# A change to a kernel

A Trainium2 kernel in raw Bass. Each change is traced through the code before it is run; then its result is given, and at the end why.

## The inputs

From the reference program:

~~~python
D_MODEL = 1024
BATCH = 1
SEQ = 256
DEPTH = 1
GRID_W = 64
CTX_LEN = 256
HEAD_DIM = 64
ROPE_THETA = 10000.0
NORM_EPS = 1e-6
Q_BLOCK = 128
DIFF_HEADS = 4
DIFF_V_DIM = 2 * HEAD_DIM
DIFF_WIDTH = DIFF_HEADS * DIFF_V_DIM
GQA_Q_HEADS = 8
GQA_KV_HEADS = 2
GQA_GROUP = GQA_Q_HEADS // GQA_KV_HEADS
GQA_WIDTH = GQA_Q_HEADS * HEAD_DIM
MIX_WIDTH = DIFF_WIDTH + GQA_WIDTH
GQA_KV_WIDTH = GQA_KV_HEADS * HEAD_DIM
IN_COLS = 3 * DIFF_WIDTH + GQA_WIDTH + 2 * GQA_KV_WIDTH
_IN_SPLITS = (DIFF_WIDTH, 2 * DIFF_WIDTH, 3 * DIFF_WIDTH,
              3 * DIFF_WIDTH + GQA_WIDTH, 3 * DIFF_WIDTH + GQA_WIDTH + GQA_KV_WIDTH)
PEER_HEADS = 8
PEER_N_KEYS = 128
PEER_N_EXPERTS = PEER_N_KEYS * PEER_N_KEYS
PEER_QUERY_DIM = 256
PEER_HALF = PEER_QUERY_DIM // 2
PEER_TOPK = 16
PEER_CHUNK = 128
CONV_WIDTH = 512
CONV_K = 31
HGRN_HEADS = 4
HGRN_DK = 128
HGRN_DV = 128
HGRN_KW = HGRN_HEADS * HGRN_DK
HGRN_VW = HGRN_HEADS * HGRN_DV
CHUNK = 64
MEM_LEN = 256
XA_HEADS = 4
TOP_K = 2
def setup_inputs(seed=0):
    out = dict(first_inputs(seed))
    for name, value in second_inputs(seed + 1).items():
        if name != "x":
            out[name + "_2"] = value
    return out
def setup_inputs(seed=0):
    import zlib
    import numpy as np
    out = dict(_drawn_inputs(seed))
    spreads = {}
    factors = {'norm1_g': 5.014,
     'norm2_g': 5.535,
     'diff_lq1': 8.0,
     'diff_subln_g': 2.946,
     'gqa_q_norm_g': 8.0,
     'gqa_k_norm_g': 8.0,
     'norm_mix_g_2': 3.256,
     'conv_ln_g_2': 25.837,
     'conv_ln_b_2': 28.834,
     'hgrn_onorm_g_2': 7.222,
     'norm_xa_g_2': 8.0,
     'norm_mem_g_2': 4.026,
     'router_group_b_2': 64.0,
     'router_expert_b_2': 29.304,
     'final_norm_g_2': 7.861,
     'diff_lq2': 2.9,
     'conv_b_2': 8.0,
     'norm_ffn_g_2': 8.0,
     'router_group_w_2': 2.99,
     'router_expert_w_2': 2.887,
     'moe_w_gate_2': 2.777}
    for name, (base, spread) in spreads.items():
        noise = np.random.default_rng([zlib.crc32(name.encode()), seed]).standard_normal(out[name].shape)
        drawn = base * np.exp(spread * noise) if base else spread * noise
        out[name] = jnp.asarray(drawn.astype(out[name].dtype))
    for name, factor in factors.items():
        out[name] = (out[name] * factor).astype(out[name].dtype)
    return out
~~~

## The kernel

This version passes the check below. Parts that the changes do not touch are left out, as marked.

~~~python
import math
from contextlib import ExitStack
import numpy as np
import concourse.bass as bass
from concourse import mybir
F32 = mybir.dt.float32
F32R = mybir.dt.float32r
U32 = mybir.dt.uint32
I32 = mybir.dt.int32
ALU = mybir.AluOpType
ACT = mybir.ActivationFunctionType
AX = mybir.AxisListType.X
P = 128
D = 1024
KT = D // P
T = 256
TT = T // P
HD = 64
NH_DIFF = 4
EPS = 1e-6
LAMBDA_INIT = 0.8 - 0.6 * math.exp(-0.3 * 0)
UNIT = 1024
RING = 4
PH, PKEYS, PTOP = 8, 128, 16
# ... lines 25 to 30 left out
BLOCKS = 2 * PH * PTOP
STAGES = TT * PH
# ... lines 33 to 36 left out
EARLY = 8
FIRST_TILE, LAST_TILE, BOTH = (0,), (1,), (0, 1)
QUERIES = [(n, FIRST_TILE) for n in range(EARLY)] + [(8, BOTH), (9, BOTH), (6, LAST_TILE), (10, BOTH), (7, LAST_TILE), (11, BOTH),
# ... lines 40 to 117 left out
def base(name):
    return BASE[name]
def build(nc, t):
    ctx = ExitStack()
    with ctx:
# ... lines 123 to 128 left out
        def S(name):
            name = FAMILY.get(name, name)
            if name not in sems:
                sems[name] = ctx.enter_context(nc.semaphore(name))
            return sems[name]
        def three(ap, n):
            return ap.rearrange("p (a b) -> p a b", a=n)
        def wide(ap, n):
            return ap.unsqueeze(1).broadcast_to([P, n, ap.shape[1]])
        def each(ap, n):
            return ap.unsqueeze(2).broadcast_to([P, ap.shape[1], n])
# ... lines 140 to 142 left out
        X = sb("X", KT * T)
        H = sb("H", KT * T)
        ring = sb("ring", RING * 2 * UNIT)
        big = sb("big", P * T)
        misc = sb("misc", 2300 + 4096)
        small, work = misc[:, 0:2300], misc[:, 2300:6396]
        bank = [ctx.enter_context(nc.psum_tensor(f"bank{i}", [P, 512], F32)) for i in range(8)]
# ... lines 150 to 152 left out
        def v(name, i=0, n=1):
            a, _ = VEC[name]
            return vec[:, a + i:a + i + n]
        def area(start, cols):
            return big[:, start:start + cols]
        ident, ones, halves, swap = cst("ident"), cst("ones"), cst("halves"), cst("swap")
        Xv, Hv = three(X[:], KT), three(H[:], KT)
        mod3 = three(modT[:], 48)
# ... lines 161 to 187 left out
        early = [area(17408, UNIT), area(6528, UNIT), area(7552, UNIT), small[:, 700:1724], area(10240, UNIT), area(11264, UNIT),
                 area(14848, UNIT), area(15872, UNIT)]
# ... lines 190 to 194 left out
        mod_in = (misc[:, 252:2300], misc[:, 4348:6396])
# ... lines 196 to 217 left out
        digit_u, digit = three(small[:, 508:540].bitcast(U32), 2), three(small[:, 540:572], 2)
        sif, ids = three(small[:, 572:604], 2), three(small[:, 604:636], 2)
        rows_f = small[:, 636:652]
# ... lines 221 to 234 stand in the diff
        up = area(0, 4 * (CONV_K - 1 + T)).rearrange("p (c t) -> p c t", c=4)
        cv = area(1152, 1024).rearrange("p (c t) -> p c t", c=4)
        caT = three(area(2176, 1024), 4)
# ... lines 238 to 254 left out
        w_hi = [split_parts[:, a:a + UNIT] for a in (4096, 5120)]
        first_parts = [nc.alloc_sbuf_tensor_at(f"first{i}_parts", [P, cols], F32R, offset=place_of[where] + 4 * a).ap()
                       for i, (where, a, cols) in enumerate((("big", 17408, 2048), ("H", 0, 2048), ("big", 19456, 4096),
# ... lines 258 to 265 left out
        fg_mix = small[:, 660:668]
# ... lines 267 to 281 left out
        slot_at += [[H[:], work[:, 2048:4096]], [X[:], work[:, 0:2048]]]
# ... lines 283 to 365 left out
        def _(sp):
            def load_pair(n, src):
                s = n % RING
                sp.dma_start(ring[:, s * 2 * UNIT:(s + 1) * 2 * UNIT], src).then_inc(S(f"ring_full{s}"), 16)
# ... lines 370 to 410 left out
            sp.wait_ge(S(f"gathered{(BLOCKS - 1) % GATHERS}"), 16 * ((BLOCKS - 1) // GATHERS + 1))
# ... lines 412 to 414 left out
            for m in range(RING, PAIRS2):
# ... lines 416 to 424 left out
                if m == 32:
                    sp.dma_start(ffn_g, t["ffn_g"].broadcast_to([P, D])).then_inc(S("router_in"), 16)
# ... lines 427 to 462 left out
            sp.dma_start(fin_g, t["final_g"].broadcast_to([P, D])).then_inc(S("final_in"), 16)
# ... lines 464 to 482 left out
        def _(pool):
# ... lines 484 to 489 left out
            for b in range(BLOCKS):
                if b % PTOP == 0:
                    pool.wait_ge(S("rows_ready"), b // PTOP + 1)
                if b >= GATHERS:
                    pool.wait_ge(S("block_done"), b - GATHERS + 1)
# ... lines 495 to 497 left out
        def _(act):
            chain = [0]
            def link(ins):
                chain[0] += 1
                ins.then_inc(S("act_own"), 1)
                act.wait_ge(S("act_own"), chain[0])
# ... lines 504 to 511 left out
            act.activation(sq[:, :, T:2 * T], Xv, ACT.Square).then_inc(S("sq1_ready"), 1)
            act.wait_ge(S("ctx_in"), 16)
            act.activation(sq[:, :, 0:T], ctxT, ACT.Square).then_inc(S("sq1_ready"), 1)
            act.wait_ge(S("ss1_ready"), base("ss1_ready") + 1)
            act.wait_ge(S("eps_ready"), base("eps_ready") + 1)
            act.activation(rs1, bank[6][:], ACT.Sqrt, scale=1.0 / D, bias=eps).then_inc(S("std1_ready"), 1)
            for n in range(4):
                first_done(act, "mod", 4 * n + 3)
                act.activation(mod_rows[:, n * 512:(n + 1) * 512], bank[n][:], ACT.Copy).then_inc(S("mod_rows_taken"), 1)
            act.wait_ge(S("gs1_ready"), base("gs1_ready") + 1)
            for k in range(KT):
                act.wait_ge(S("normed1"), k + 1)
                act.activation(hAll[:, k, 0:T], hAll[:, k, 0:T], ACT.Identity, scale=gs_c[:, k:k + 1],
                               bias=mod3[:, k, 1:2]).then_inc(S("h_ctx_ready"), 1)
# ... lines 526 to 529 left out
            for half in range(2):
                c = slice(4 * half, 4 * half + 4)
                act.activation(hAll_hi[:, c, :], hAll[:, c, :], ACT.Copy).then_inc(S("hAll_hi_ready"), 1)
            def lead_in(m):
# ... lines 534 to 538 left out
                act.activation(high_of(m), split_unit(m), ACT.Copy).then_inc(S("in_hi_ready"), 1)
            dst = {"dk": lambda i: dkT[:, i, :], "gk": lambda i: gkT, "dq": lambda i: dqT[:, i, :],
                   "gq": lambda i: gqT[:, i, :], "gv": lambda i: gvs, "dv": lambda i: dvs[:, 2 * (i % 2):2 * (i % 2) + 2, 2 * P * (i // 2):2 * P * (i // 2 + 1)]}
            for n, (what, i) in enumerate(W_IN_UNITS):
# ... lines 543 to 546 left out
                act.activation(dst[what](i), src, ACT.Copy).then_inc(S("win_taken"), 1)
                if n in (6, 7, 8, 9, 10, 12):
                    lead_in((6, 7, 8, 9, 10, 12).index(n))
                if (what, i) == ("gk", 0):
                    act.wait_ge(S("win_taken"), n + 1)
                    act.activation(sq[:, 0, :], gkT, ACT.Square).then_inc(S("sqg_ready"), 1)
                if what == "gq":
                    act.wait_ge(S("win_taken"), n + 1)
                    act.activation(sq[:, 2 + i // 2, (i % 2) * T:(i % 2 + 1) * T], gqT[:, i, :], ACT.Square).then_inc(S("sqg_ready"), 1)
                if n in (8, 14, 15):
                    j = (8, 14, 15).index(n)
                    act.wait_ge(S("ssg_ready"), base("ssg_ready") + j + 1)
                    act.activation((rsk, rsg[:, 0:512], rsg[:, 512:1024])[j], bank[6][:], ACT.Sqrt, scale=1.0 / HD,
                                   bias=eps).then_inc(S("stdg_ready"), 1)
                if n == 13:
                    act.wait_ge(S("rest_summed"), 1)
                    act.activation(rest_rows, bank[7][:], ACT.Copy).then_inc(S("rest_rows_taken"), 1)
            set_table(ACT.Exp)
            act.wait_ge(S("rest_summed"), 2)
            act.activation(rest_rows, bank[7][:], ACT.Copy).then_inc(S("rest_rows_taken"), 1)
            def exps(i):
                slot = P_slot(i)
                for r in range(2):
# ... lines 570 to 573 left out
                    act.activation(Pb[:, slot, r, :], bank[score_bank(i, r)][:], ACT.Exp, scale=HD ** -0.5,
                                   bias=nmx[:, c:c + 1], accum_out=rsum[:, c:c + 1]).then_inc(S("exp_ready"), 1)
# ... lines 576 to 582 left out
            def square_od(tt):
                act.wait_ge(S("o_taken"), 8 * tt + 4)
                act.activation(sqo, oT[:, tt, 0:4, :].rearrange("p a b -> p (a b)"), ACT.Square).then_inc(S(("sqo_ready", "sqo1_ready")[tt]), 1)
            def root_od0():
                act.wait_ge(S("sso_ready"), base("sso_ready") + 1)
                act.activation(rs_od, bank[0][:], ACT.Sqrt, scale=1.0 / P, bias=eps).then_inc(S("stdo_ready"), 1)
            def root_od1():
                act.wait_ge(S("sso1_ready"), base("sso1_ready") + 1)
                act.activation(rs_od, bank[2][:], ACT.Sqrt, scale=1.0 / P, bias=eps).then_inc(S("stdo1_ready"), 1)
            def square_x1(ks):
                for k in ks:
                    act.wait_ge(S("x1_ready"), base("x1_ready") + k + 1)
                    act.activation(sq2[0][:, k, :], Xv[:, k, 0:P], ACT.Square).then_inc(S("sq2_ready"), 1)
            def square_x1_last():
                act.wait_ge(S("x1_ready"), base("x1_ready") + 16)
                act.activation(sq2[1], Xv[:, :, P:T], ACT.Square).then_inc(S("sq2b_ready"), 1)
            def root_x1(tt):
                name = ("ss2_ready", "ss2b_ready")[tt]
                act.wait_ge(S(name), base(name) + 1)
                act.activation(rs2, bank[7 - tt][:, 0:P], ACT.Sqrt, scale=1.0 / D, bias=eps).then_inc(
                    S(("std2_ready", "std2b_ready")[tt]), 1)
            def shift_h2(tt):
                for k in range(KT):
                    act.wait_ge(S("h2_scaled"), 8 * tt + k + 1)
                    h = Hv[:, k, tt * P:(tt + 1) * P]
                    act.activation(h, h, ACT.Identity, bias=mod3[:, 24 + k, 0:1]).then_inc(S("h2_ready"), 1)
            def take_query(m):
                n, tiles = QUERIES[m]
# ... lines 611 to 616 left out
                act.activation(qh[:, m % 2, of(tiles)], bank[4][:, of(tiles)], ACT.Copy).then_inc(S("qh_ready"), 1)
            def take_scores(m):
                n, tiles = QUERIES[m]
# ... lines 620 to 624 left out
                for tt in tiles:
                    ins = act.activation((sc[:, n % 2, :], sc1[:, n, :])[tt], bank[4][:, T + tt * P:T + tt * P + P], ACT.Copy)
                ins.then_inc(S("sc_ready"), 1)
            def take_x_pairs(tt, bs):
                for b in bs:
                    act.wait_ge(S("x_pairs_turned"), 4 * tt + b + 1)
                    act.activation(x_pairs[tt][:, b // 2, (b % 2) * 512:(b % 2 + 1) * 512], bank[2 * tt + b % 2][:], ACT.Copy).then_inc(S("x_pairs_ready"), 1)
            def take_gate(s):
                act.wait_ge(S("gate_turned"), s + 1)
                a = PTOP * (s % 2)
                act.activation(gate_r[:, a:a + PTOP].rearrange("p (j g) -> p g j", g=2),
                               bank[7][:, 32:48].rearrange("p (g j) -> p g j", g=2), ACT.Copy).then_inc(S("gate_taken"), 1)
            def gate_exp(s):
                act.wait_ge(S("best_ready"), s + 1)
                act.activation(gate[:, s % 2, :], best[:, s % 2, :], ACT.Exp, bias=gmax[:, s % 2:s % 2 + 1],
                               accum_out=gsum[:, s % 2:s % 2 + 1]).then_inc(S("gate_exp"), 1)
            def take_kv(u):
                what, i = ("xk", u) if u < 8 else ("xv", u - 8)
                first_done(act, what, i)
                if what == "xk":
                    ins = act.activation(xkT[:, i, :], bank[5][:, 0:T], ACT.Copy)
                else:
                    ins = act.activation(xv[:, :, i * P:(i + 1) * P], three(bank[5][:, 0:T], TT), ACT.Copy)
                ins.then_inc(S("kv_taken"), 1)
            def weigh(b):
                c = slice(b % 32, b % 32 + 1)
                act.wait_ge(S("dot_ready"), b + 1)
                link(act.activation(acts[:, c], dots[:, c], ACT.Gelu))
                if b % PTOP == 0:
                    act.wait_ge(S("gate_taken"), b // PTOP + 1)
                link(act.activation(weights[:, c], acts[:, c], ACT.Copy, scale=gate_r[:, c]))
# ... lines 656 to 665 stand in the diff
                    take_PT(i - 2)
            square_od(0)
            take_PT(6)
            exps(8)
# ... lines 670 to 673 left out
            set_table(ACT.Sqrt)
# ... lines 675 to 692 left out
            for b in range(BLOCKS):
# ... lines 694 to 705 left out
                if s + 1 < STAGES:
# ... lines 707 to 723 left out
                if s == 6:
                    if c == 5:
                        act.wait_ge(S("mem_in"), base("mem_in") + 16)
                        act.activation(sqm, memn, ACT.Square).then_inc(S("sqm_ready"), 1)
                    if c == 11:
                        act.wait_ge(S("ssm_ready"), base("ssm_ready") + 1)
                        act.activation(rsm, bank[5][:, 0:T], ACT.Sqrt, scale=1.0 / D, bias=eps).then_inc(S("stdm_ready"), 1)
                if s in KV_STAGES and c in [2 * q + 2 for q in KV_PAIRS]:
# ... lines 732 to 746 stand in the diff
                    "gc": lambda i: (gcs[:, i, :], ACT.Sigmoid), "gr": lambda i: (grs[:, i, :], ACT.Sigmoid),
                    }
            def take2(units):
# ... lines 750 to 754 left out
            act.wait_ge(S("H3_ready"), base("H3_ready") + KT)
            act.activation(h_hi, Hv, ACT.Copy).then_inc(S("h3_hi_ready"), 1)
            def lead2(m):
# ... lines 758 to 761 left out
                act.activation(w_hi[m % 2], second_unit(n), ACT.Copy).then_inc(S("w2_hi_ready"), 1)
# ... lines 763 to 770 left out
            for lev in range(LEVELS + 2):
                if lev <= LEVELS:
                    act.wait_ge(S("dist_ready"), lev + 1)
                    act.activation(DE, DE, ACT.Exp).then_inc(S("decay_ready"), 1)
                if lev == 0:
# ... lines 776 to 782 stand in the diff
                    for m in range(PARTS[lev - 1], PARTS[lev]):
                        take2(BETWEEN[m:m + 1])
                        lead2(m + 2)
            act.wait_ge(S("cross_mm"), base("cross_mm") + 1)
            act.activation(cross, three(bank[7][:], 4), ACT.Copy).then_inc(S("cross_ready"), 1)
            for n in range(2):
                act.wait_ge(S("rec_ready"), n + 1)
                o_ = och[:, 2 * n:2 * n + 2, :].rearrange("p h t -> p (h t)")
                act.activation(o_, bank[6 + n][:], ACT.Copy)
                act.activation(sqh[:, 2 * n:2 * n + 2, :].rearrange("p h t -> p (h t)"), bank[6 + n][:], ACT.Square).then_inc(S("sqh_ready"), 1)
            act.wait_ge(S("conv_centred"), base("conv_centred") + 1)
            act.activation(sqc, cv, ACT.Square).then_inc(S("sqc_ready"), 1)
            take2([("gr", 4)])
            act.wait_ge(S("varc_ready"), base("varc_ready") + 1)
            act.activation(rstdc, bank[5][:, 0:T], ACT.Sqrt, scale=1.0 / CC, bias=eps).then_inc(S("stdc_ready"), 1)
            for n in range(2):
                act.wait_ge(S("ssh_ready"), base("ssh_ready") + n + 1)
                act.activation(rsh[:, n * 512:(n + 1) * 512], bank[6 + n][:], ACT.Sqrt, scale=1.0 / P, bias=eps).then_inc(S("stdh_ready"), 1)
            act.wait_ge(S("ms2_taken"), base("ms2_taken") + 1)
            act.activation(rs2n, rs2n, ACT.Sqrt, scale=1.0 / D, bias=eps).then_inc(S("std2n_ready"), 1)
            take2([("gr", 5)])
            act.wait_ge(S("conv_normed"), base("conv_normed") + 1)
            for i in range(4):
                act.activation(cv[:, i, :], cv[:, i, :], ACT.Silu, scale=v("conv_ln_g", i), bias=v("conv_ln_b", i)).then_inc(S("conv_act"), 1)
            act.wait_ge(S("conv_act"), 4)
            act.activation(cv_hi, cv, ACT.Copy).then_inc(S("cv_hi_ready"), 1)
            take2([("gr", i) for i in (6, 7)])
            for n in range(2):
                act.wait_ge(S("och_normed"), 2 * n + 2)
                act.activation(och_hi[:, 2 * n:2 * n + 2, :], och[:, 2 * n:2 * n + 2, :], ACT.Copy).then_inc(S("och_hi_ready"), 1)
            set_table(ACT.Sqrt)
            for m in range(18, 22):
                lead2(m)
            for i in range(4):
                lead2(22 + i)
                act.wait_ge(S("merged"), i + 1)
                act.activation(mix_hi[:, 2 * i:2 * i + 2, :], gcs[:, 2 * i:2 * i + 2, :], ACT.Copy).then_inc(S("mix_hi_ready"), 1)
            for k in range(KT):
# ... lines 821 to 823 left out
                act.activation(sqn[:, k, :], Xv[:, k, :], ACT.Square).then_inc(S("sqn_ready"), 1)
                act.activation(h_hi[:, k, :], Xv[:, k, :], ACT.Copy, scale=v("norm_xa_g", k)).then_inc(S("h4_hi_ready"), 1)
# ... lines 826 to 828 left out
            act.activation(rsn, bank[6][:, 0:T], ACT.Sqrt, scale=1.0 / D, bias=eps).then_inc(S("stdn_ready"), 1)
            def x_exp(h):
                act.wait_ge(S("xmax_ready"), base("xmax_ready") + h + 1)
                for qt in range(TT):
                    c = 2 * h + qt
                    ins = act.activation(xP[:, h, qt, :], bank[4 + h % 2][:, qt * T:(qt + 1) * T], ACT.Exp, scale=1.0 / 16.0,
                                         bias=xnmx[:, c:c + 1], accum_out=xrs[:, c:c + 1])
                ins.then_inc(S("xexp_ready"), 1)
            def take_xPT(h):
                act.wait_ge(S("xPT_mm"), h + 1)
                act.activation(xPT[:, h, :, :].rearrange("p k q -> p (k q)"), bank[6 + h % 2][:], ACT.Copy).then_inc(S("xPT_ready"), 1)
# ... lines 840 to 843 left out
            def take_values(h):
                act.wait_ge(S("xpv_ready"), base("xpv_ready") + h + 1)
                act.activation(h_hi[:, 2 * h:2 * h + 2, :], three(second_bank("xq", 4 + h)[:], 2), ACT.Copy).then_inc(S("xo_hi_ready"), 1)
# ... lines 847 to 863 left out
            def take_turned(half, sums):
                act.wait_ge(S("x_turned"), half + 1)
                for tt in range(TT):
                    act.activation(junk5[:, 2 * half + tt, :], x_turned[2 * tt + half], ACT.Square, accum_out=sums[:, tt:tt + 1]).then_inc(S("ss5_tok"), 1)
            def copy_turned(half):
                if half == 1:
                    act.wait_ge(S("h_tok_ready"), base("h_tok_ready") + 2)
                for tt in range(TT):
                    act.activation(x_tok[:, tt, half * 512:(half + 1) * 512], x_turned[2 * tt + half], ACT.Copy).then_inc(S("x_tok_ready"), 1)
# ... lines 873 to 877 left out
            for tt in range(TT):
                act.wait_ge(S("ss5_tok"), 3 + tt)
                act.activation(ss5[:, tt:tt + 1], second5[:, tt:tt + 1], ACT.Sqrt, scale=1.0 / D, bias=bias5[:, tt:tt + 1]).then_inc(S("std5_ready"), 1)
# ... lines 881 to 895 left out
            def take_y(q):
                act.wait_ge(S("down_mm"), q + 1)
                act.wait_ge(S("selT_ready"), q + 1)
                for b in range(2):
                    nc.scalar.activation(y_hi[:, 512 * b:512 * (b + 1)], bank[6 + b][:], ACT.Copy, scale=w_slot).then_inc(S("y_hi_ready"), 1)
# ... lines 901 to 909 left out
            for tt in range(TT):
                act.wait_ge(S("x5_ready"), base("x5_ready") + tt + 1)
                act.activation(hg_spent[:, tt * 512:(tt + 1) * 512], x5[:, tt, 0:512], ACT.Square, accum_out=fin_part[:, tt:tt + 1]).then_inc(S("part5_ready"), 1)
                act.wait_ge(S("part5_ready"), base("part5_ready") + tt + 1)
                act.activation(fin_part[:, tt:tt + 1], fin_part[:, tt:tt + 1], ACT.Identity, scale=1.0 / D, bias=eps).then_inc(S("part5_scaled"), 1)
            for tt in range(TT):
                if tt == 0:
                    act.wait_ge(S("ss5_first"), 1)
                else:
                    act.wait_ge(S("x5_ready"), base("x5_ready") + tt + 3)
                    act.activation(hg_spent[:, tt * 512:(tt + 1) * 512], x5[:, tt, 512:1024], ACT.Square, accum_out=ss5[:, tt:tt + 1]).then_inc(S("ss5_ready"), 1)
                    act.wait_ge(S("ss5_ready"), base("ss5_ready") + 1)
                act.wait_ge(S("part5_scaled"), base("part5_scaled") + tt + 1)
                act.activation(ss5[:, tt:tt + 1], ss5[:, tt:tt + 1], ACT.Sqrt, scale=1.0 / D, bias=fin_part[:, tt:tt + 1]).then_inc(S("std6_ready"), 1)
        @block.tensor
        def _(pe):
# ... lines 926 to 959 left out
            def sum_rest(half):
                pe.wait_ge(S("mod_pair_done"), 8 * half + 8)
# ... lines 962 to 969 left out
            def turn_rest(half):
                pe.wait_ge(S("rest_rows_taken"), half + 1)
# ... lines 972 to 983 left out
            for what, i in W_IN_UNITS:
# ... lines 985 to 1025 left out
                if n_win == 7:
# ... lines 1027 to 1031 left out
                    nc.tensor.matmul(bank[6][:], halves, sq[:, 0, :], start=True, stop=True).then_inc(S("ssg_ready"), 1)
# ... lines 1033 to 1036 left out
                if n_win in (14, 15):
# ... lines 1038 to 1040 left out
                    nc.tensor.matmul(bank[6][:], halves, sq[:, 2 + g, :], start=True, stop=True).then_inc(S("ssg_ready"), 1)
# ... lines 1042 to 1092 left out
            def sum_od0():
                pe.wait_ge(S("sqo_ready"), base("sqo_ready") + 1)
                pe.wait_ge(S("exp_ready"), base("exp_ready") + 14)
                nc.tensor.matmul(bank[0][:], ones, sqo, start=True, stop=True).then_inc(S("sso_ready"), 1)
            def sum_od1():
                pe.wait_ge(S("exp_ready"), base("exp_ready") + 32)
                pe.wait_ge(S("sqo1_ready"), base("sqo1_ready") + 1)
                nc.tensor.matmul(bank[2][:], ones, sqo, start=True, stop=True).then_inc(S("sso1_ready"), 1)
# ... lines 1101 to 1137 left out
            def query(m):
# ... lines 1139 to 1145 left out
                if m >= 1:
                    pe.wait_ge(S("sc_ready"), m)
# ... lines 1148 to 1163 left out
            def turn_x_pairs(tt, bs):
                for b in bs:
                    g, half = b // 2, b % 2
# ... lines 1167 to 1174 left out
            def turn_picks(picks, at):
                of_pair = picks.rearrange("p (j i) -> p i j", i=2)
                for g in range(2):
                    a = at + g * PTOP // 2
                    for i in range(2):
                        last = nc.tensor.matmul(bank[7][HALF * i:HALF * (i + 1), a:a + PTOP // 2], ident[:, HALF * g:HALF * (g + 1)],
                                                of_pair[:, i, :], start=True, stop=True)
                return last
            def turn_rows(s):
                pe.wait_ge(S("rows_f_ready"), s + 1)
                if s >= 1:
                    pe.wait_ge(S("gate_taken"), s)
# ... lines 1187 to 1191 left out
            def add_pair(p):
                tt = p // (BLOCKS // 4)
                at_tile = p % (BLOCKS // 4)
# ... lines 1195 to 1197 left out
                for half in range(2):
                    a = UNIT + 512 * half
                    for g in range(2):
                        b = 2 * p + g
                        last = nc.tensor.matmul(bank[2 * tt + half][HALF * g:HALF * (g + 1), :], diag[:, b % DIAGS, :],
                                                gathered[b % GATHERS][:, a:a + 512], start=(at_tile == 0), stop=(at_tile == BLOCKS // 4 - 1))
                last.then_inc(S("block_done"), 2)
            def sum_mem():
                pe.wait_ge(S("sqm_ready"), base("sqm_ready") + 1)
                for k in range(KT):
                    last = nc.tensor.matmul(bank[5][:, 0:T], ones, sqm[:, k, :], start=(k == 0), stop=(k == KT - 1))
                last.then_inc(S("ssm_ready"), 1)
            def kv(u):
# ... lines 1211 to 1213 left out
                else:
                    pe.wait_ge(S("kv_taken"), u)
                if u < 8:
                    for k in range(KT):
                        last = nc.tensor.matmul(bank[5][:, 0:T], w[:, k, :], memn[:, k, :], start=(k == 0), stop=(k == KT - 1))
                else:
                    for tt in range(TT):
                        for k in range(KT):
# ... lines 1222 to 1232 stand in the diff
                    transposes(i - 2)
                if i == 1:
                    turn_rest(1)
# ... lines 1236 to 1261 left out
            for p in range(BLOCKS // 2):
                s, q = p // HALF_PAIRS, p % HALF_PAIRS
                if s + 1 < STAGES:
# ... lines 1265 to 1283 left out
                if (s, q) in ((7, 2), (7, 4)):
                    turn_x_pairs(1, range(0, 2) if q == 2 else range(2, 4))
                if (s, q) == (6, 4):
                    sum_mem()
# ... lines 1288 to 1306 stand in the diff
                n = at2[0]
                assert SECOND[n] == (what, i)
                at2[0] += 1
                if n % 2 == 0:
# ... lines 1311 to 1388 left out
                                pe.wait_ge(S(ready), base(ready) + k + 1)
                            last = nc.tensor.matmul(b[:, 0:T], w[:, k, :], rhs[:, k, :], start=(k == 0), stop=(k == KT - 1))
                    last.then_inc(S("second_unit_done"), 1)
            project([("ca", 0)], Hv, "H3_ready")
# ... lines 1393 to 1399 stand in the diff
                if lev <= LEVELS:
                    pe.wait_ge(S("qke_ready"), lev + 1)
                if lev == LEVELS:
                    for h in range(4):
# ... lines 1404 to 1416 left out
                if lev < 2:
                    project([("i", 2 * lev), ("i", 2 * lev + 1)], Hv)
# ... lines 1419 to 1433 left out
            for i in range(4):
                last = nc.tensor.matmul(bank[4][:, 0:T], ones, cv[:, i, :], start=(i == 0), stop=(i == 3))
            last.then_inc(S("meanc_ready"), 1)
            project([("gr", 4)], Hv)
            pe.wait_ge(S("sqc_ready"), base("sqc_ready") + 1)
            for i in range(4):
                last = nc.tensor.matmul(bank[5][:, 0:T], ones, sqc[:, i, :], start=(i == 0), stop=(i == 3))
            last.then_inc(S("varc_ready"), 1)
            for n in range(2):
                pe.wait_ge(S("sqh_ready"), base("sqh_ready") + n + 1)
                nc.tensor.matmul(bank[6 + n][:], ones, sqh[:, 2 * n:2 * n + 2, :].rearrange("p h t -> p (h t)"),
                                 start=True, stop=True).then_inc(S("ssh_ready"), 1)
            project([("gr", i) for i in range(5, 8)], Hv)
# ... lines 1447 to 1559 left out
            nc.tensor.matmul(bank[4][:, 64:96], ones, chosen[:, 1, :], start=False, stop=True).then_inc(S("places_mm"), 1)
# ... lines 1561 to 1657 left out
        def _(dve):
            chain = [0]
            def link(ins):
                chain[0] += 1
                ins.then_inc(S("dve_own"), 1)
                dve.wait_ge(S("dve_own"), chain[0])
# ... lines 1664 to 1689 left out
            for k in range(KT):
                dve.tensor_scalar(hAll[:, k, T:2 * T], hAll[:, k, T:2 * T], gs_x[:, k:k + 1], mod3[:, k, 0:1],
                                  ALU.mult, ALU.add).then_inc(S("h_x_ready"), 1)
# ... lines 1693 to 1712 left out
            def rope(x, n):
# ... lines 1714 to 1721 left out
                dve.tensor_tensor(x, rt[:, 0, 0:n, :], rt[:, 1, 0:n, :], ALU.add).then_inc(S("rope_done"), 1)
# ... lines 1723 to 1757 left out
            def take_rest(half):
                dve.wait_ge(S("rest_turned"), half + 1)
# ... lines 1760 to 1782 left out
            def normalise(i):
# ... lines 1784 to 1787 left out
                if not item(i)[2]:
                    dve.tensor_scalar(b, b, rinv[:, c + 1:c + 2], lam, ALU.mult, ALU.mult).then_inc(S("P2_scaled"), 1)
                    dve.wait_ge(S("P2_scaled"), i + 1 if i < 8 else i - 3)
                    dve.scalar_tensor_tensor(a, a, rinv[:, c:c + 1], b, ALU.mult, ALU.add).then_inc(S("P_ready"), 1)
# ... lines 1792 to 1804 left out
            def add_out(tt, ns):
                for n in ns:
# ... lines 1807 to 1811 left out
                    dve.scalar_tensor_tensor(x, out_place(tt, n), mod3[:, 16 + n, 0:1], x,
                                             ALU.mult, ALU.add).then_inc(S("x1_ready"), 1)
            def scale_h2(tt):
# ... lines 1815 to 1820 left out
                for k in range(KT):
                    dve.scalar_tensor_tensor(Hv[:, k, a], Xv[:, k, a], gs2[:, k:k + 1], rs2, ALU.mult, ALU.mult).then_inc(S("h2_scaled"), 1)
# ... lines 1823 to 1828 left out
            def top_keys(s, d):
                tt, n = s // PH, 2 * (s % PH) + d
                dve.wait_ge(S("sc_ready"), STEP_OF[n, tt] + 1)
# ... lines 1832 to 1836 left out
            def expert_rows(s):
# ... lines 1838 to 1849 left out
                dve.scalar_tensor_tensor(rows_f, ids[:, 0, :], float(PKEYS), ids[:, 1, :], ALU.mult, ALU.add).then_inc(S("rows_f_ready"), 1)
# ... lines 1851 to 1860 left out
            def dot(b):
                if b % (BLOCKS // 2) == 0:
                    dve.wait_ge(S("x_pairs_ready"), 4 * (b // (BLOCKS // 2)) + 4)
# ... lines 1864 to 1875 left out
            for i in range(8):
                if i == 2:
                    link(take_rest(1))
                    link(dve.tensor_scalar(gs2, mod3[:, 32:40, 0], 1.0, None, ALU.add))
# ... lines 1880 to 1901 left out
            dve.tensor_tensor(pair_ident, ident[:, 0:HALF], ident[:, HALF:P], ALU.add).then_inc(S("pair_ident_ready"), 1)
# ... lines 1903 to 1911 left out
            for b in range(BLOCKS):
                s, c = b // PTOP, b % PTOP
                if s + 1 < STAGES:
# ... lines 1915 to 1923 left out
                        normalise_gate(s + 1)
                if (s, c) == (1, 9):
                    normalise_od(1)
                if (s, c) == (2, 10):
# ... lines 1928 to 1933 stand in the diff
                if c % 2 == 1 and b // 2 - 1 in ATTEND_AT:
                    u = ATTEND_AT[b // 2 - 1]
                    take_o(u - 3)
                    if u < 16:
                        maxima(u)
# ... lines 1939 to 1959 stand in the diff
            dve.memset(KE, 0.0)
            dve.memset(scT, 0.0)
            dve.memset(up[:, :, 0:CONV_K - 1], 0.0)
            dve.wait_ge(S("h3_hi_ready"), base("h3_hi_ready") + 1)
            dve.tensor_tensor(h_lo, Hv, h_hi, ALU.subtract).then_inc(S("h3_lo_ready"), 1)
            dve.wait_ge(S("lb_ready"), base("lb_ready") + 1)
            link(dve.tensor_scalar(lb1, lb, -1.0, 1.0, ALU.mult, ALU.add))
# ... lines 1967 to 1980 left out
            for i in range(4):
                ins = dve.tensor_scalar(ff[:, i, :], ff[:, i, :], lb1[:, i:i + 1], lb[:, i:i + 1], ALU.mult, ALU.add)
            ins.then_inc(S("f_ready"), 1)
            dve.wait_ge(S("f_ready"), base("f_ready") + 1)
            dve.tensor_scalar(kk, ff, -1.0, 1.0, ALU.mult, ALU.add).then_inc(S("kk_ready"), 1)
            some_taps(TAPS_EARLY[2])
            dve.wait_ge(S("logf_ready"), base("logf_ready") + 1)
            for i in range(4 * TT):
                ins = dve.tensor_tensor_scan(cum[:, i * P:(i + 1) * P], ones, DE[:, i * P:(i + 1) * P], 0.0, ALU.mult, ALU.add)
# ... lines 1990 to 2001 left out
            for lev in range(LEVELS + 1):
                half = 1 << lev
                a, b = ([x.rearrange("p (m z n) -> p m z n", z=2, n=half)[:, :, z, :] for x in (cum, DE, QE, KE, kkf, qqf)]
# ... lines 2005 to 2007 left out
                ref = cum0[:, :, half - 1:half].broadcast_to([P, 4 * T // (2 * half), half])
# ... lines 2009 to 2068 left out
            for i in range(4):
# ... lines 2070 to 2072 left out
                for k in (2 * i, 2 * i + 1):
                    dve.scalar_tensor_tensor(Xv[:, k, :], Xv[:, k, :], v("final_norm_g", k), rs2n, ALU.mult, ALU.mult).then_inc(S("x2n_ready"), 1)
            for i in range(4):
# ... lines 2076 to 2078 left out
                dve.tensor_tensor(gcs[:, 2 * i:2 * i + 2, :], gcs[:, 2 * i:2 * i + 2, :], grs[:, 2 * i:2 * i + 2, :], ALU.add).then_inc(S("merged"), 1)
# ... lines 2080 to 2085 left out
            dve.tensor_tensor(r_w, r_w, each(v("norm_ffn_g", 0, 8), 36), ALU.mult).then_inc(S("router_scaled"), 1)
            for i in range(8):
                second_done(dve, "mix", i)
                dve.tensor_tensor(Xv[:, i, :], second_bank("mix", i)[:, 0:T], Xv[:, i, :], ALU.add).then_inc(S("x3_ready"), 1)
                dve.wait_ge(S("h4_hi_ready"), base("h4_hi_ready") + i + 1)
                dve.wait_ge(S("x3_ready"), base("x3_ready") + i + 1)
                dve.scalar_tensor_tensor(h_lo[:, i, :], Xv[:, i, :], v("norm_xa_g", i), h_hi[:, i, :], ALU.mult, ALU.subtract).then_inc(S("h4_lo_ready"), 1)
# ... lines 2093 to 2107 left out
            def x_normalise(h):
# ... lines 2109 to 2111 left out
                dve.tensor_tensor(xP[:, h, :, :], xP[:, h, :, :], each(xri[:, c], T), ALU.mult).then_inc(S("xP_ready"), 1)
# ... lines 2113 to 2132 left out
            for i in range(8):
                second_done(dve, "xo", i)
                dve.tensor_tensor(Xv[:, i, :], second_bank("xo", i)[:, 0:T], Xv[:, i, :], ALU.add).then_inc(S("x4_ready"), 1)
# ... lines 2136 to 2147 left out
                if i == 6:
                    dve.wait_ge(S("ss5_tok"), 2)
                    dve.tensor_scalar(bias5, first5, 1.0 / D, EPS, ALU.mult, ALU.add).then_inc(S("bias5_ready"), 1)
# ... lines 2151 to 2187 left out
            dve.scalar_tensor_tensor(eid, gif.broadcast_to([P, TT, TOP_K]), float(PER_GROUP), eif, ALU.mult, ALU.add).then_inc(S("eid_ready"), 1)
# ... lines 2189 to 2271 left out
def lay_out(inputs):
# ... lines 2273 to 2351 left out
    for lev in range(LEVELS):
        half = 1 << lev
# ... lines 2354 to 2372 left out
~~~

## The check

Each version is built for the chip and then run in the instruction-level simulator with its race detector on. The run must end, and the outputs must be finite and agree with the reference within bounds. A version can fail by a data race, a semaphore race, a deadlock, NaN or inf, wrong values, a read of memory that it has not written, or a refusal by the build. The simulator fills memory that was never written with NaN and refuses most reads of bytes that still belong to an earlier tile. The race detector takes semaphore waits and drains, with what follows from them, as order. Queue order serves between TensorE's matmuls and transposes, except in the row-tile case below; on another engine it does not order a compute instruction's write after an earlier compute instruction's read, whatever the distance. It also counts as data races, when nothing orders them, two engines on one PSUM bank and 32-partition quadrant, reads included; two matmuls from different row tiles of one tiling mode into one bank and quadrant; and two Pool instructions in which different Q7 cores both read or both write the same 16 partitions, the cores being counted from each operand's start partition. A wait on an engine's compute instruction covers its earlier compute instructions. Most reads of SBUF or PSUM bytes last written under another tensor's name are refused, padding included.

## Change 1, to the kernel above

~~~diff
--- before.py
+++ after.py
@@ -221,14 +221,14 @@
         pair_ident = small[:, 140:140 + HALF]
         gmax, gsum = small[:, 104:106], small[:, 120:122]
         x_pairs = [three(a, 2) for a in (work[:, 2048:4096], area(10240, 2048))]
-        y_rows = three(H[:], TT)
+        y_rows = [H[:, 0:UNIT], area(4480, UNIT)]
         gathered = [area(18432 + 2 * UNIT * i, 2 * UNIT) for i in range(GATHERS)]
         ring_parts, big_parts = (
             nc.alloc_sbuf_tensor_at(f"{name}_parts", [P, cols], F32R, offset=place_of[name]).ap()
             for name, cols in (("ring", RING * 2 * UNIT), ("big", P * T)))
-        fg2, gain2 = three(misc[:, 700:1724], KT), small[:, 650:658]
+        fg2, gain2 = three(misc[:, 700:1724], KT), small[:, 668:676]
         zeros = small[:, 136:648]
-        sqx = three(area(18432, 2048), KT)
+        sqx0, sqx1 = three(H[:, UNIT:2 * UNIT], KT), three(area(18432, UNIT), KT)
         rsx = area(13440, 256)
         rs2n = area(18048, 256)
         eps2 = small[:, 659:660]
@@ -656,10 +656,10 @@
                 if b >= DIAGS:
                     act.wait_ge(S("block_done"), b - DIAGS + 1)
                 act.activation(diag[:, b % DIAGS, :], pair_ident, ACT.Copy, scale=weights[:, c]).then_inc(S("diag_ready"), 1)
-            def take_y(tt):
+            def take_y(tt, halves):
                 act.wait_ge(S("block_done"), BLOCKS // 2 * (tt + 1))
-                for half in range(2):
-                    act.activation(y_rows[:, tt, half * 512:(half + 1) * 512], bank[2 * tt + half][:], ACT.Copy).then_inc(S("y_rows_ready"), 1)
+                for half in halves:
+                    act.activation(y_rows[tt][:, half * 512:(half + 1) * 512], bank[2 * tt + half][:], ACT.Copy).then_inc(S("y_rows_ready"), 1)
             for i in range(8):
                 exps(i)
                 if i >= 2:
@@ -732,15 +732,22 @@
                     take_kv(kv)
                     kv += 1
                 if (s, c) == (PH, 4):
-                    take_y(0)
+                    take_y(0, range(2))
+                if (s, c) == (PH + 1, 0):
+                    act.wait_ge(S("x2_first_ready"), KT)
+                    act.activation(sqx0, Xv[:, :, 0:P], ACT.Square).then_inc(S("sqx_first_ready"), 1)
+                if (s, c) == (PH + 1, 6):
+                    act.wait_ge(S("ssx_first_ready"), 1)
+                    act.activation(rs2n[:, 0:P], bank[6][:, P:T], ACT.Copy)
+                    act.activation(rsx[:, 0:P], bank[6][:, 0:P], ACT.Sqrt, scale=1.0 / D, bias=eps2).then_inc(S("stdx_first_ready"), 1)
                 weigh(b)
-            take_y(1)
+            take_y(1, (0,))
             set_table(ACT.Sqrt)
             for k in range(KT):
                 act.wait_ge(S("x2_ready"), base("x2_ready") + k + 1)
-                act.activation(sqx[:, k, :], Xv[:, k, :], ACT.Square).then_inc(S("sqx_ready"), 1)
+                act.activation(sqx1[:, k, :], Xv[:, k, P:T], ACT.Square).then_inc(S("sqx_ready"), 1)
             act.wait_ge(S("ssx_ready"), base("ssx_ready") + 1)
-            act.activation(rsx, bank[1][:, 0:T], ACT.Sqrt, scale=1.0 / D, bias=eps2).then_inc(S("stdx_ready"), 1)
+            act.activation(rsx[:, P:T], bank[1][:, 0:P], ACT.Sqrt, scale=1.0 / D, bias=eps2).then_inc(S("stdx_ready"), 1)
             out2 = {"f": lambda i: (ff[:, i, :], ACT.Sigmoid), "q": lambda i: (qq[:, i, :], ACT.Silu),
                     "i": lambda i: (vi[:, :, i * P:(i + 1) * P], ACT.Copy), "ca": lambda i: (caT[:, i, :], ACT.Copy),
                     "cg": lambda i: (sgate[:, i, :], ACT.Sigmoid), "g": lambda i: (gg[:, i, :], ACT.Silu),
@@ -776,7 +783,7 @@
                     lead2(0)
                     lead2(1)
                     act.wait_ge(S("ms2_ready"), base("ms2_ready") + 1)
-                    act.activation(rs2n, bank[6][:, 0:T], ACT.Copy).then_inc(S("ms2_taken"), 1)
+                    act.activation(rs2n[:, P:T], bank[6][:, 0:P], ACT.Copy).then_inc(S("ms2_taken"), 1)
                 if lev in (1, 2):
                     take2([("i", 2 * lev - 2), ("i", 2 * lev - 1)])
                 if lev >= 1:
@@ -1222,11 +1229,25 @@
                             last = nc.tensor.matmul(bank[5][:, tt * P:(tt + 1) * P], memn[:, k, tt * P:(tt + 1) * P], w[:, k, :],
                                                     start=(k == 0), stop=(k == KT - 1))
                 last.then_inc(S("first_unit_done"), 1)
-            def turn_y(tt):
-                pe.wait_ge(S("y_rows_ready"), 2 * tt + 2)
+            def turn_first_y():
+                pe.wait_ge(S("y_rows_ready"), 2)
                 for n in range(8):
-                    a = (n % 2) * T + tt * P
-                    nc.tensor.transpose(bank[4 + n // 2][:, a:a + P], y_rows[:, tt, n * P:(n + 1) * P], ident).then_inc(S("y_turned"), 1)
+                    nc.tensor.transpose(bank[n // 4][:, (n % 4) * P:(n % 4 + 1) * P], y_rows[0][:, n * P:(n + 1) * P], ident).then_inc(S("y_turned"), 1)
+            def sum_first_x2():
+                pe.wait_ge(S("fg2_ready"), base("fg2_ready") + 1)
+                pe.wait_ge(S("sqx_first_ready"), 1)
+                for k in range(KT):
+                    nc.tensor.matmul(bank[6][:, 0:P], fg2[:, k, :], sqx0[:, k, :], start=(k == 0), stop=(k == KT - 1))
+                for k in range(KT):
+                    last = nc.tensor.matmul(bank[6][:, P:T], ones, sqx0[:, k, :], start=(k == 0), stop=(k == KT - 1))
+                last.then_inc(S("ssx_first_ready"), 1)
+            def turn_last_y():
+                pe.wait_ge(S("y_rows_ready"), 3)
+                for n in range(8):
+                    if n == 4:
+                        pe.wait_ge(S("y_half_ready"), 1)
+                    a = (n % 2) * T
+                    nc.tensor.transpose(bank[4 + n // 2][:, a:a + P], y_rows[1][:, n * P:(n + 1) * P], ident).then_inc(S("y_turned"), 1)
             for i in range(9):
                 scores(i)
                 if i >= 2:
@@ -1288,19 +1309,21 @@
                 if s in KV_STAGES and q in KV_PAIRS:
                     kv(kvs)
                     kvs += 1
+                if (s, q) == (PH, 4):
+                    turn_first_y()
+                if (s, q) == (PH + 1, 1):
+                    sum_first_x2()
                 add_pair(p)
                 if p in QUERY_AT:
                     key_scores(QUERY_AT[p])
-                if p == BLOCKS // 2 - 2:
-                    pe.wait_ge(S("sc_ready"), len(QUERIES))
-                    pe.wait_ge(S("kv_taken"), 16)
-                    pe.wait_ge(S("gate_taken"), STAGES)
-                    turn_y(0)
-            turn_y(1)
-            pe.wait_ge(S("fg2_ready"), base("fg2_ready") + 1)
+            pe.wait_ge(S("sc_ready"), len(QUERIES))
+            pe.wait_ge(S("kv_taken"), 16)
+            pe.wait_ge(S("gate_taken"), STAGES)
+            pe.wait_ge(S("stdx_first_ready"), 1)
+            turn_last_y()
             for k in range(KT):
                 pe.wait_ge(S("sqx_ready"), base("sqx_ready") + k + 1)
-                last = nc.tensor.matmul(bank[1][:, 0:T], fg2[:, k, :], sqx[:, k, :], start=(k == 0), stop=(k == KT - 1))
+                last = nc.tensor.matmul(bank[1][:, 0:P], fg2[:, k, :], sqx1[:, k, :], start=(k == 0), stop=(k == KT - 1))
             last.then_inc(S("ssx_ready"), 1)
             at2 = [0]
             def take2(what, i):
@@ -1393,7 +1416,7 @@
             project([("cg", 0)] + [(w, i) for i in range(1, 4) for w in ("ca", "cg")], Hv)
             project([(w, i) for w in ("f", "q") for i in range(4)], Hv)
             for k in range(KT):
-                last = nc.tensor.matmul(bank[6][:, 0:T], ones, sqx[:, k, :], start=(k == 0), stop=(k == KT - 1))
+                last = nc.tensor.matmul(bank[6][:, 0:P], ones, sqx1[:, k, :], start=(k == 0), stop=(k == KT - 1))
             last.then_inc(S("ms2_ready"), 1)
             qe, ke = (x.rearrange("p (h t n) -> p h t n", h=4, t=TT) for x in (QE, KE))
             for lev in range(LEVELS + 2):
@@ -1928,6 +1951,24 @@
                     scale_h2(1)
                 if (s, c) in ((6, 12), (6, 14)):
                     mem_norm(range(0, 4) if c == 12 else range(4, 8))
+                if (s, c) == (PH, 10):
+                    link(dve.tensor_tensor(gain2, v("final_norm_g", 0, 8), v("final_norm_g", 0, 8), ALU.mult))
+                    link(dve.tensor_scalar(gain2, gain2, EPS, None, ALU.add))
+                    dve.memset(eps2, EPS * EPS)
+                    dve.tensor_copy(fg2, each(gain2, P)).then_inc(S("fg2_ready"), 1)
+                    dve.tensor_tensor(fg_mix, v("final_norm_g", 0, 8), v("norm_mix_g", 0, 8), ALU.mult).then_inc(S("fg_mix_ready"), 1)
+                if (s, c) in ((PH, 12), (PH, 14)):
+                    for n in range(0, 4) if c == 12 else range(4, 8):
+                        dve.wait_ge(S("y_turned"), n + 1 if n >= 4 else 4)
+                        dve.scalar_tensor_tensor(Xv[:, n, 0:P], bank[n // 4][:, (n % 4) * P:(n % 4 + 1) * P], mod3[:, 40 + n, 0:1], Xv[:, n, 0:P],
+                                                 ALU.mult, ALU.add).then_inc(S("x2_first_ready"), 1)
+                if (s, c) == (PH + 1, 10):
+                    dve.wait_ge(S("stdx_first_ready"), 1)
+                    dve.wait_ge(S("fg_mix_ready"), base("fg_mix_ready") + 1)
+                    link(dve.reciprocal(rsx[:, 0:P], rsx[:, 0:P]))
+                if (s, c) in ((PH + 1, 12), (PH + 1, 14)):
+                    for k in range(0, 4) if c == 12 else range(4, 8):
+                        dve.scalar_tensor_tensor(Hv[:, k, 0:P], Xv[:, k, 0:P], fg_mix[:, k:k + 1], rsx[:, 0:P], ALU.mult, ALU.mult)
                 dot(b)
                 if c % 2 == 1:
                     add_out(1, OUT_AT.get(b // 2, ()))
@@ -1939,21 +1980,18 @@
                     if u < 17:
                         normalise(u - 1)
             dve.wait_ge(S("dot_ready"), BLOCKS)
-            link(dve.tensor_tensor(gain2, v("final_norm_g", 0, 8), v("final_norm_g", 0, 8), ALU.mult))
-            link(dve.tensor_scalar(gain2, gain2, EPS, None, ALU.add))
-            dve.memset(eps2, EPS * EPS)
-            dve.tensor_copy(fg2, each(gain2, P)).then_inc(S("fg2_ready"), 1)
-            dve.tensor_tensor(fg_mix, v("final_norm_g", 0, 8), v("norm_mix_g", 0, 8), ALU.mult).then_inc(S("fg_mix_ready"), 1)
+            dve.wait_ge(S("block_done"), BLOCKS)
+            dve.tensor_copy(y_rows[1][:, 512:1024], bank[3][:]).then_inc(S("y_half_ready"), 1)
             for n in range(8):
                 dve.wait_ge(S("y_turned"), 8 + (n | 1) + 1)
-                dve.scalar_tensor_tensor(Xv[:, n, :], bank[4 + n // 2][:, (n % 2) * T:(n % 2 + 1) * T], mod3[:, 40 + n, 0:1], Xv[:, n, :],
+                dve.scalar_tensor_tensor(Xv[:, n, P:T], bank[4 + n // 2][:, (n % 2) * T:(n % 2) * T + P], mod3[:, 40 + n, 0:1], Xv[:, n, P:T],
                                          ALU.mult, ALU.add).then_inc(S("x2_ready"), 1)
             dve.wait_ge(S("stdx_ready"), base("stdx_ready") + 1)
             dve.wait_ge(S("x2_ready"), base("x2_ready") + 8)
             dve.wait_ge(S("fg_mix_ready"), base("fg_mix_ready") + 1)
-            link(dve.reciprocal(rsx, rsx))
+            link(dve.reciprocal(rsx[:, P:T], rsx[:, P:T]))
             for k in range(KT):
-                dve.scalar_tensor_tensor(Hv[:, k, :], Xv[:, k, :], fg_mix[:, k:k + 1], rsx, ALU.mult, ALU.mult).then_inc(S("H3_ready"), 1)
+                dve.scalar_tensor_tensor(Hv[:, k, P:T], Xv[:, k, P:T], fg_mix[:, k:k + 1], rsx[:, P:T], ALU.mult, ALU.mult).then_inc(S("H3_ready"), 1)
             dve.tensor_tensor(lbd, v("lb", 0, 4), v("lb", 4, 4), ALU.subtract).then_inc(S("lbd_ready"), 1)
             dve.wait_ge(S("H3_ready"), base("H3_ready") + KT)
             dve.memset(QE, 0.0)
~~~

### Trace

1. The diff, hunk by hunk.
- Buffers: `y_rows` becomes `H[:, 0:UNIT]` and `area(4480, UNIT)`; `gain2` moves to `small[:, 668:676]`; `sqx` splits into `sqx0` (`H[:, 1024:2048]`) and `sqx1` (`area(18432, UNIT)`).
- ACT: `take_y(tt, halves)`; squares and root of token tile 0 at (9,0) and (9,6), from bank 6; the tail handles tile 1 only.
- ACT later: `rs2n` takes only columns P:T from bank 6.
- PE: `turn_first_y` into banks 0 and 1; `sum_first_x2` into bank 6; `turn_last_y` into banks 4 to 7.
- PE loop: calls at (8,4) and (9,1), four waits before `turn_last_y`, and the sum in bank 1 narrowed.
- PE later: `ms2` narrowed to `sqx1`.
- DVE loop: gains at (8,10), tile 0 residual at (8,12) and (8,14), reciprocal at (9,10), H3 at (9,12) and (9,14).
- DVE tail: copy of bank 3, then the tile 1 residual and H3.

2. Buffers. `gain2` at 668:676 clears `rows_f` (636:652), `eps2` (659), `fg_mix` (660:668) and `fg2` (700:1724). The old 650:658 overlapped `rows_f`, which is still in use at stage 8, and the move ends that overlap. `sqx1` at 18432:19456 is inside gathered[0]. It is written after `x2_ready`, which follows `block_done` 256, so gather use is over. Other owners of 4480:5504, 13440:13696 and 18048:18304 during the loop, or their uses, stand in left-out lines.

3. Does `y_rows_ready` still count right? `take_y(0, range(2))` gives 2 and `take_y(1, (0,))` gives 3. `turn_first_y` waits 2 and `turn_last_y` waits 3. Transposes 0 to 3 read columns 0:512, written by ACT. At n == 4 PE waits `y_half_ready` 1, which DVE raises after writing 512:1024. Each byte has a writer ahead of its reader.

4. Bank 3 and bank 2 at the end. ACT waits `block_done` 256 and reads bank 2; DVE waits `block_done` 256 and reads bank 3. Different banks, and PE is done with both.

5. Is H dead before `sqx0`? ACT wrote `H[:, 0:1024]` at (8,4) in the passing code, after `block_done` 128. That area is k = 0..3 of both tiles, and `block_done` 128 covers PE's earlier reads of the upper half too, so it is dead as well. At (9,12) DVE writes into `y_rows[0]`, and at (9,14) into `sqx0`. It has waited `stdx_first_ready`, raised by ACT after `ssx_first_ready`, raised by PE after all reads of `sqx0` and of the earlier `y_rows[0]`. Ordered.

6. Bank 6 at stage 9. Two accumulation groups share bank 6, columns 0:128 and then 128:256. The second start clears the bank's bits, but the first group has already ended, and the Trainium skill's PSUM page says the data is kept. ACT reads both after `ssx_first_ready`. PE's next writes in bank 6 follow its wait on `stdx_first_ready` 1, whose ACT instruction comes after the Copy. No conflict on the printed lines.

7. DVE reads after DVE writes. `gain2` is linked twice before `fg2`. `rsx[:, 0:P]` is linked. `fg_mix` is waited for. `Xv[:, k, 0:P]` is covered because `stdx_first_ready` follows ACT's wait for `x2_first_ready` 8. Tile 0's H3 writes carry no increment, but tile 1's `H3_ready` comes later on DVE and covers them. `eps2` precedes `fg2_ready`, which PE waits for before the sums that ACT awaits.

8. Does anything deadlock? ACT reaches block 132 and waits `block_done` 128, pairs 0 to 63, which need diags below 128 only. PE at pair 68 waits `y_rows_ready` 2 from block 132. PE at pair 73 waits `sqx_first_ready` from ACT at block 144, which waits for DVE at (8,14), block 142. DVE there needs `y_turned` 8 from pair 68. No cycle appears.

9. The turned tile 0 in banks 0 and 1. PE runs `nc.tensor.transpose(bank[n // 4][:, (n % 4) * P:...` with one increment of `y_turned` each: n = 0..3 fill bank 0, n = 4..7 fill bank 1. DVE runs `dve.wait_ge(S("y_turned"), n + 1 if n >= 4 else 4)`.
- n = 0..3: wait 4. All bank 0 transposes are complete. Clean, while PE may be in bank 1.
- n = 4: wait 5. Transpose 4 is complete; transposes 5, 6 and 7 into bank 1 are not covered. DVE reads `bank[1][:, 0:128]` on all four quadrants.
- n = 5: wait 6, with 6 and 7 uncovered. n = 6: wait 7, with 7 uncovered. n = 7: wait 8, clean.
The columns are disjoint, but the bank and quadrants are the same. The Trainium skill's PSUM page says a TensorE write and a VectorE read there collide even at disjoint columns. The tail's loop instead waits `8 + (n | 1) + 1`, the last transpose of each bank.

10. Does another wait by DVE before (8,14) cover transpose 7? The turn is at pair 68, ahead of `add_pair(68)`, so a `block_done` of 138 would cover it. DVE has done `dot(141)`; its gather was issued after `block_done` 141 - GATHERS + 1. The big buffer holds 32768 columns, and (32768 - 18432) / 2048 allows at most 7 gathers. With 7 the value is 135, with 6 it is 136: both are met by pair 67, before the turn. With 5 or fewer it would reach 137, so pair 68. GATHERS is left out. A take of stage 9's turned rows could also cover it, if PE turns them after pair 68's turn; those lines are left out. ACT's `diag` ring orders ACT, not DVE. No printed line closes the gap.

11. Weighing. Counts, deadlock, the H reuse, bank 6 and the tail close on printed lines. The fault met first is step 9's: DVE's reads of bank 1 for n = 4..6 against PE transposes up to 7, which the per-transpose count does not order. An order through GATHERS or the row turn is possible but not shown. Values would likely be right, so the forecast is a report of a PSUM bank race rather than a wrong result.

Verdict before the run: it fails with a data race (chance of passing: 22 in 100).

### Result

The version failed with a data race.

~~~text
PsumBankConflict: PSUM bank conflict (core 0): DVE READ(bank1) and the earlier PE WRITE(bank1) both use PSUM bank 1, partitions 0-31, and nothing orders them: the earlier instruction is PE instruction #1616 and engine DVE is only synchronized with PE instructions through #1613.
Prior Instruction I-6866 :  PE Matmult out=[dt.float32@bank1_set+384:[[512, 128], [1, 128]]] in=[dt.float32@const_set:[[1280, 128], [1, 128]], dt.float32@H_set+896:[[2048, 128], [1, 128]]] start_tensor_calc=True stop_tensor_calc=True is_transpose=True tile_size=(128, 128) tile_position=(0, 0)  update:S[y_turned]++1
Current Instruction I-12014 : DVE TensorScalarPtr wait:S[y_turned]>=5 out=[dt.float32@X_set+1024:[[2048, 128], [1, 128]]] in=[dt.float32@bank1_set:[[512, 128], [1, 128]], dt.float32@modT_set+88:[[96, 128], [1, 1]], dt.float32@X_set+1024:[[2048, 128], [1, 128]]] op0=AluOpType.mult reverse0=False op1=AluOpType.add reverse1=False apply_transpose=False is_tensor_scalar_addr=False is_scalar_tensor_tensor=True is_tensor_tensor_scan=False negate_second_output=False  update:S[x2_first_ready]++1
~~~

## Trying a fix

Step 9 found this: the DVE instruction waits y_turned >= 5 for n = 4, while PE instruction #1616, transpose 7 at bank1 column 384, lies beyond #1613, transpose 4. The repair makes every read of bank 1 wait for 8, the count of that bank's last transpose.

~~~diff
--- before.py
+++ after.py
@@ -1960,5 +1960,5 @@
                 if (s, c) in ((PH, 12), (PH, 14)):
                     for n in range(0, 4) if c == 12 else range(4, 8):
-                        dve.wait_ge(S("y_turned"), n + 1 if n >= 4 else 4)
+                        dve.wait_ge(S("y_turned"), 8 if n >= 4 else 4)
                         dve.scalar_tensor_tensor(Xv[:, n, 0:P], bank[n // 4][:, (n % 4) * P:(n % 4 + 1) * P], mod3[:, 40 + n, 0:1], Xv[:, n, 0:P],
                                                  ALU.mult, ALU.add).then_inc(S("x2_first_ready"), 1)
~~~

With 4 for bank 0 and 8 for bank 1, each DVE read follows all transposes into its bank. All eight increments come from turn_first_y in one run before add_pair(68), with no wait on DVE between them, so the larger count adds no cycle. The tail already waits per bank. What remains is a second fault hidden behind the first, above all in area(4480, UNIT), rsx and rs2n, whose other owners during the loop, or their uses, are left out. Chance of passing: 66 in 100.

The patched version passed the check.

The run confirms that the patch cures the fault and that the version has no other that the check sees; the patched version was not run on a chip. It gives up only the overlap of DVE's first reads of bank 1 with the later transposes into that bank, an overlap that was the fault itself. No other printed wait on `y_turned` needs mending: the tail already waits for each bank's last transpose.

## Why change 1 failed

The rule: two engines may not use one PSUM bank and 32-partition quadrant at once, even at disjoint columns. It stands in the check and in the Trainium skill's PSUM page. Before the change, all transposes of `y_rows` were read in the tail, where `8 + (n | 1) + 1` waits for the last transpose of each bank.

A run on a chip could give wrong values: that page reports that such a pair raises `PSUM_COLLISION` and that colliding reads mostly return wrong data. Whether the two would overlap in time on a chip is not run.

The trace in hindsight. The forecast of a PSUM bank race was right. Step 9 decided it, and its count holds for n = 4, 5 and 6.

Step 10 left two covers open, the value of GATHERS and the turn of stage 9's rows. The result settles it: nothing that DVE had waited for covered transpose 7. Step 2 left open other owners of 4480:5504, 13440:13696 and 18048:18304. The patched version passes with the same areas, so no fault that the check sees lies there. Step 8's finding of no deadlock is borne out likewise.

To carry over. When several matmuls or transposes fill one PSUM bank with one increment each, check each access by another engine to the same 32-partition quadrants of that bank: it must be ordered against every one of them, not only the one whose columns it uses. Either it waits for the last of them, or those that come later wait for it.
